# A change to a kernel

A Trainium2 kernel in Tile. Each change is traced through the code before it is run; then its result is given, and at the end why.

## The inputs

From the reference program:

~~~python
D_MODEL = 2048
BATCH = 1
SEQ = 256
DEPTH = 2
N_MIXERS = 2
N_LAYERS_A = (DEPTH + N_MIXERS - 1) // N_MIXERS
N_LAYERS_B = DEPTH // N_MIXERS
CHUNK = 64
EPS = 1e-6
A_HEADS = 8
A_DV = D_MODEL // A_HEADS
A_DK = A_DV // 2
A_QK = A_HEADS * A_DK
A_V = A_HEADS * A_DV
A_IN = 2 * A_QK + 2 * A_V + 4 * A_HEADS
B_EXPAND = 128
B_HEADS = D_MODEL // B_EXPAND
B_DK = B_EXPAND
B_DV = D_MODEL // B_HEADS
B_F = B_HEADS * B_DK
B_V = B_HEADS * B_DV
B_IN = 3 * B_F + 2 * B_V
D_FF = 5504
CONV_W = 3
kernel_name = "hybrid_mlstm_hgrn2_convglu_encoder"
_drawn_inputs = setup_inputs
def setup_inputs(seed: int = 0) -> dict:
    key = jax.random.key(seed)
    ks = jax.random.split(key, 20)
    f32 = jnp.float32
    nrm = lambda k, shape, scale: jax.random.normal(k, shape, f32) * scale
    i_bias = -3.0 + 0.1 * jax.random.normal(ks[0], (N_LAYERS_A, 2, A_HEADS), f32)
    f_bias = jnp.linspace(3.0, 6.0, A_HEADS, dtype=f32) + 0.1 * jax.random.normal(ks[1], (N_LAYERS_A, 2, A_HEADS), f32)
    b_gate = jnp.stack([i_bias[:, 0], f_bias[:, 0], i_bias[:, 1], f_bias[:, 1]], axis=1).reshape(N_LAYERS_A, 4 * A_HEADS)
    return {
        "x": jax.random.normal(ks[2], (BATCH, SEQ, D_MODEL), f32),
        "norm_mix_g": 1.0 + nrm(ks[3], (DEPTH, D_MODEL), 0.02),
        "norm_ffn_g": 1.0 + nrm(ks[4], (DEPTH, D_MODEL), 0.02),
        "mlstm_w_in": nrm(ks[5], (N_LAYERS_A, D_MODEL, A_IN), D_MODEL ** -0.5),
        "mlstm_b_gate": b_gate,
        "mlstm_head_g": 1.0 + nrm(ks[6], (N_LAYERS_A, A_V), 0.02),
        "mlstm_w_out": nrm(ks[7], (N_LAYERS_A, A_V, D_MODEL), A_V ** -0.5),
        "hgrn_w_in": nrm(ks[8], (N_LAYERS_B, D_MODEL, B_IN), D_MODEL ** -0.5),
        "hgrn_lb": nrm(ks[9], (DEPTH, B_F), 0.5),
        "hgrn_head_g": 1.0 + nrm(ks[10], (N_LAYERS_B, B_V), 0.02),
        "hgrn_w_out": nrm(ks[11], (N_LAYERS_B, B_V, D_MODEL), B_V ** -0.5),
        "ffn_w_up": nrm(ks[12], (DEPTH, D_MODEL, 2 * D_FF), D_MODEL ** -0.5),
        "ffn_conv_w": nrm(ks[13], (DEPTH, CONV_W, D_FF), CONV_W ** -0.5),
        "ffn_conv_b": nrm(ks[14], (DEPTH, D_FF), 0.02),
        "ffn_w_down": nrm(ks[15], (DEPTH, D_FF, D_MODEL), D_FF ** -0.5),
        "final_g": 1.0 + nrm(ks[16], (D_MODEL,), 0.02),
    }
def setup_inputs(seed=0):
    import zlib
    import numpy as np
    out = dict(_drawn_inputs(seed))
    spreads = {}
    factors = {'mlstm_head_g': 3.77,
     'hgrn_head_g': 21.318,
     'ffn_conv_b': 3.556,
     'final_g': 8.444,
     'norm_ffn_g': 3.522}
    for name, (base, spread) in spreads.items():
        noise = np.random.default_rng([zlib.crc32(name.encode()), seed]).standard_normal(out[name].shape)
        drawn = base * np.exp(spread * noise) if base else spread * noise
        out[name] = __import__('jax').numpy.asarray(drawn.astype(out[name].dtype))
    for name, factor in factors.items():
        out[name] = (out[name] * factor).astype(out[name].dtype)
    return out
~~~

## The kernel

This version passes the check below. Parts that the changes do not touch are left out, as marked.

~~~python
from contextlib import ExitStack
import numpy as np
import concourse.bass as bass
import concourse.tile as tile
from concourse import mybir
F32 = mybir.dt.float32
F32R = mybir.dt.float32r
I32 = mybir.dt.int32
AF = mybir.ActivationFunctionType
ALU = mybir.AluOpType
PSUM = bass.MemoryType.PSUM
P = 128
T = 256
D = 2048
KT = D // P
FT = 5504 // P
FA = 22
FB = FT - FA
AH = 8
BH = 16
EPS = 1e-6
QSCALE = 128 ** -0.5
BIG = 1.0e4
NEG = -3.0e38
_COLS = [
    ("mix_g", 2 * KT), ("ffn_g", 2 * KT), ("a_head_g", KT), ("b_head_g", KT),
    ("lb", 2 * KT), ("b_gate", 1), ("conv_b", 2 * FT), ("conv_w", 2 * 3 * FT),
]
OFF, _n = {}, 0
for _name, _w in _COLS:
    OFF[_name] = _n
    _n += _w
NPP = _n
STEP = 1.9
SPREAD = 2.4
LOOK = 3
RAW = 3
WB = 4
MORE = 2
MIX = 5
LEAD = 48
TEMP = 3
GATES = 4 * AH
SEVEN = (0, 1, 2, 3, 4, 5, 6, 7, 8), (0, 1, 2, 3, 4, 5, 6, 7)
STORED = 2 * (len(SEVEN[0]) + len(SEVEN[1]))
BY_TRANSFERS = (9, 25.0), (17, 29.5)
FIRST = 13, 9
START = 26.0, 62.0
SCRATCH = 4096
SEVEN_MIX = (2, 4, 6)
QUAD = 32
LEVELS = (1, 2, 4, 8, 16, 32, 64)
FINE = 5
C_ID, C_LV = 0, 128
NKEPT = C_LV + FINE * QUAD
C_MF, C_MB, C_SUM = 0, 256, 512
NCST = NKEPT + C_SUM + 128
def trunk_kernel(ctx, tc, xT, x_d, fg_d, pp_d, cst_d, w_gate, w_first, w_aq, w_ak, w_av, w_ao, w_aout, w_ao2,
                 w_bq, w_bv, w_bg, w_bout, w_bo2, w_up, w_d0, w_d1, out, mscr, tscr):
    nc = tc.nc
    act, dve, pool, pe = nc.scalar, nc.vector, nc.gpsimd, nc.tensor
    keep = ctx.enter_context(tc.tile_pool(name="keep", bufs=1))
    wpool = ctx.enter_context(tc.tile_pool(name="wpool", bufs=1))
    ev = ctx.enter_context(tc.tile_pool(name="ev", bufs=1))
    psm = ctx.enter_context(tc.tile_pool(name="psm", bufs=4, space=PSUM))
    psa = ctx.enter_context(tc.tile_pool(name="psa", bufs=4, space=PSUM))
    pp = keep.tile([P, NPP], F32, name="pp")
    cst = keep.tile([P, NKEPT], F32, name="cst")
    ones = keep.tile([P, T], F32, name="ones")
    pad = keep.tile([P, 8], F32, name="pad")
    hmx = keep.tile([P, 2], F32, name="mhalf")
    hm = keep.tile([P, 2, D], F32, name="hm")
    ident = cst[:, C_ID:C_ID + P]
    def col(name, i):
        o = OFF[name] + i
        return pp[:, o:o + 1]
    def aux(name):
        return psa.tile([P, 512], F32, tag="aux", name=name)
    class Side:
        def __init__(self):
            self.now, self.jobs, self.behind = 0.0, [], []
        def push(self, gen, behind=False):
            (self.behind if behind else self.jobs).append([gen, self.now])
        def step(self, job):
            try:
                job[1] = self.now + (next(job[0]) or STEP)
            except StopIteration:
                (self.jobs if job in self.jobs else self.behind).remove(job)
        def tick(self, dt):
            self.now += dt
            for job in self.jobs + self.behind:
                if job[1] <= self.now:
                    self.step(job)
        def until(self, ready, behind=False):
            while not ready():
                them = self.jobs + self.behind if behind else list(self.jobs)
                assert them
                for job in them:
                    self.step(job)
        def drain(self):
            self.until(lambda: not self.jobs)
    side, held = Side(), []
    class Chunk:
        def __init__(self, kind, src, nk, x, done, before=None, swap=(), first=False, paced=False, hold=False):
            self.swap, self.first, self.paced, self.hold = swap, first, paced, hold
            self.kind, self.src, self.nk, self.x, self.done, self.before = kind, src, nk, x, done, before
            self.width = {"fm": 256, "tm": 512, "st": 512}[kind]
    pin = tc.keep_in_program_order
    turns = dict(w=0)
    def load_raw(src, b0, b1, start=nc.sync.dma_start):
        raw = wpool.tile([P, 2048], F32, tag="raw", bufs=RAW, name="raw")
        start(raw[:, :b1 - b0], src[:, b0:b1])
        return raw
    def split_weights(chunks):
        def parts(r, m, pin=lambda ins: ins, more=None):
            where, bufs = wpool, WB
            if more is not None:
                turns["w"] += 1
                if turns["w"] % 3 == 0:
                    where, bufs = more, MORE
            wh, wl = (where.tile([P, 1024], F32R, tag=n, bufs=bufs, name=n) for n in ("wh", "wl"))
            pin(act.copy(wh[:, :m], r))
            pin(dve.tensor_tensor(wl[:, :m], r, wh[:, :m].bitcast(F32), ALU.subtract))
            return wh, wl
        first, loaded = chunks[0], []
        raws = first.load(loaded, chunks[1])
        for k in range(KT):
            if k == 0:
# ... lines 129 to 133 left out
        for ch in chunks[1:]:
# ... lines 135 to 138 left out
            for b0 in range(0, total, 2048):
                b1 = min(total, b0 + 2048)
                raw = loaded.pop(0) if loaded else load_raw(ch.src, b0, b1, late if ch.paced else nc.sync.dma_start)
                for c0 in range(0, b1 - b0, 1024):
                    m = min(1024, b1 - b0 - c0)
                    at = b0 + c0 if ch is chunks[1] else total
                    if at == 0:
                        first.gate()
                    if at < LOOK * 1024:
                        wh, wl = parts(raw[:, c0:c0 + m], m, pin)
                    elif ch is chunks[2] and b0 == c0 == 0:
                        wh, wl = parts(raw[:, c0:c0 + m], m, first.behind_v)
                    else:
                        wh, wl = parts(raw[:, c0:c0 + m], m)
                    if at == (LOOK - 1) * 1024:
                        first.sums()
                    yield wh, wl, m // ch.width
    def temporary(pool_, name):
        return pool_.tile([P, 1536], F32, tag="avc", bufs=TEMP if pool_.name == "ff" else 2, name=name)
    def split_squares(ch, parts):
        units, raws, kept = (ch.nk + 1) // 2, {}, {}
        side.until(lambda: not ch.waits, True)
        def raw(u):
            if u not in raws and u < units:
                n = 1536 if u in ch.stored else min(2048, 1024 * ch.nk - 2048 * u)
                raws[u] = load_raw(ch.src, 2048 * u, 2048 * u + n)
                if u in ch.stored:
                    kept[u] = temporary(ch.pool, "T")
                    nc.sync.dma_start(kept[u], ch.stored[u][:, 0:1536])
                    nc.sync.dma_start(raws[u][:, 1536:2048], ch.stored[u][:, 1536:2048])
            return raws.get(u)
        def combine(u):
            r, T = raw(u), temporary(ch.pool, "T")
            B11, B22, B21, B12 = (r[:, j * 512:(j + 1) * 512] for j in range(4))
            T2, T3, T4 = (T[:, j * 512:(j + 1) * 512] for j in range(3))
            for x, y, out in ((B12, B22, T3), (B12, B11, B12), (B22, B12, T2), (B21, T2, T4)):
                dve.tensor_tensor(out, x, y, ALU.add)
            kept[u] = T
# ... lines 177 to 187 left out
    def banks():
        return [psm.tile([P, 512], F32, tag="mm", name="mm") for _ in range(2)]
    def squares_by_seven(ch, fetch, ready):
        P1, P6, P7, P5 = psm_ = banks() + banks()
        C11, C12, C21, C22 = psa_ = [aux("pc") for _ in range(4)]
        begun = set()
        held.append(ch)
        def product(ps, x, w, stop, pin=lambda ins: ins):
            (xh, xl), (wh, wl) = x, w
            for i, (a, b) in enumerate(((xh, wh), (xh, wl), (xl, wh))):
                pin(pe.matmul(ps, a, b, start=id(ps) not in begun, stop=stop and i == 2))
                begun.add(id(ps))
        def half(x, t):
            return x[:, t * P:(t + 1) * P], x[:, T + t * P:T + (t + 1) * P]
        def block(p, i):
            return tuple(w[:, i * 512:(i + 1) * 512] for w in p)
        units, last = (ch.nk + 1) // 2, max(ch.seven)
        def tail(u):
            for _ in range(3):
                fetch()
            p, q, r = (ready.pop(0)[:2] for _ in range(3))
            x0, x1, x2 = (ch.x(2 * u + i) for i in range(3))
            ws = ((block(p, 0), block(q, 0), block(r, 0)), (block(q, 1), block(p, 1), block(r, 1)))
            for i in ch.order:
                for x, w in zip((x0, x1, x2), ws[i % 2]):
                    product(psa_[i], half(x, i // 2), w, x is x2, pin)
                ch.bank(psa_[i], i)
# ... lines 215 to 230 left out
            def products(*them):
                for ps, x, w in them:
                    product(ps, x, w, u == last and ps in psm_)
                    side.tick(0.65)
            def piece():
                fetch()
                q = ready.pop(0)[:2]
                return block(q, 0), block(q, 1)
# ... lines 239 to 259 left out
    def stream(chunks):
        pieces = split_weights(chunks)
        ready = []
        def fetch():
            p = next(pieces, None)
            if p is not None:
                ready.append(p)
        for _ in range(LOOK):
            fetch()
        for ch in chunks:
# ... lines 270 to 309 left out
            ch.done(ps)
    def split(dst, src, gcol, pin=lambda ins: ins):
        pin(act.activation(dst[:, 0:T], src, AF.Copy, scale=gcol))
        pin(dve.scalar_tensor_tensor(dst[:, T:2 * T], src, gcol, dst[:, 0:T].bitcast(F32), ALU.mult, ALU.subtract))
    def fm_sum(mp, ps, dst):
        b = mp.tile([P, T], F32, tag="b", bufs=3, name="b")
        act.copy(b, ps[:, T:2 * T])
        dve.tensor_tensor(dst, ps[:, 0:T], b, ALU.add)
    def fm_scaled(mp, ps, R, dst, scale=None):
        fm_sum(mp, ps, dst)
        if scale is None:
            dve.tensor_tensor(dst, dst, R, ALU.mult)
        else:
            dve.scalar_tensor_tensor(dst, dst, scale, R, ALU.mult, ALU.mult)
    def late(dst, src):
        tc.keep_in_program_order(nc.sync.dma_start(dst, src))
    class Norm:
        def __init__(self, gname, goff):
            self.g, self.o = gname, goff
            self.xs, self.rc_, self.R_ = [None] * KT, None, None
        def take(self, k, src, g=None, *pin):
            self.xs[k] = keep.tile([P, 2 * T], F32R, tag=f"xt{k}", name=f"xt{k}")
            split(self.xs[k], src, col(self.g, self.o + k) if g is None else g, *pin)
        def squares(self, c, pin=lambda ins: ins):
            if c == 0:
                self.ss = ev.tile([P, 2, 4], F32, tag="ss8", bufs=2, name="ss8")
            cs = slice(512 * c, 512 * c + 512)
            for t in range(2):
                square(hm[:, t, cs], self.ss[:, t, c:c + 1], pin)
        def total(self, pin=lambda ins: ins):
            ss = self.ss
            pin(dve.tensor_tensor(ss[:, :, 0:2], ss[:, :, 0:2], ss[:, :, 2:4], ALU.add))
            pin(dve.tensor_tensor(ss[:, :, 0:1], ss[:, :, 0:1], ss[:, :, 1:2], ALU.add))
        def add(self, c):
            self.squares(c)
            side.push(self.turn(c))
        def turn(self, c):
            yield 2.5
            while held:
                yield 1.0
            for k0 in (4 * c, 4 * c + 2):
                self.two(k0, aux("pz"))
                yield 1.0
            if c == 3:
                self.total()
                self.finish()
                self.spread()
        def two(self, k0, pz, pin=lambda ins: ins):
            for k in (k0, k0 + 1):
                for t in range(2):
                    o = (k - k0) * T + t * P
                    pin(pe.transpose(pz[:, o:o + P], hm[:, t, k * P:(k + 1) * P], ident))
            for k in (k0, k0 + 1):
                self.take(k, pz[:, (k - k0) * T:(k - k0 + 1) * T])
        def bank(self, ps, i):
            h = hm[:, i // 2, 512 * (2 + i % 2):512 * (3 + i % 2)]
            dve.tensor_tensor(h, h, ps, ALU.add)
            if i == 3:
                self.add(3)
                return
            if i == 2:
                self.squares(2)
            for k0 in ((0, 2), (8, 10), (4, 6))[i]:
                self.two(k0, psm.tile([P, 512], F32, tag="mm", name="mm"), pin)
        def finish(self):
            sums = [self.ss[:, t, 0:1] for t in range(2)]
            rc = ev.tile([P, 2], F32, tag="rc", bufs=2, name="rc")
            for t in range(2):
                dve.tensor_scalar(rc[:, t:t + 1], sums[t], 1.0 / D, EPS, ALU.mult, ALU.add)
            pool.tensor_tensor(rc, rc, hmx, ALU.pow)
            self.rc_ = rc
        def spread(self):
            dg = ev.tile([P, T], F32, tag="dg", bufs=1, name="dg")
            for t in range(2):
                dve.tensor_scalar(dg[:, t * P:(t + 1) * P], ident, self.rc_[:, t:t + 1], None, ALU.mult)
            pr = aux("pr")
            for t in range(2):
                pe.matmul(pr[:, t * P:(t + 1) * P], ones[:, 0:P], dg[:, t * P:(t + 1) * P], start=True, stop=True)
            self.R_ = ev.tile([P, T], F32, tag="R", bufs=2, name="R")
            act.copy(self.R_, pr[:, 0:T])
        @property
        def R(self):
            side.until(lambda: self.R_ is not None)
            return self.R_
        @property
        def rc(self):
            side.until(lambda: self.rc_ is not None)
            return self.rc_
        def x(self, k):
            side.until(lambda: self.xs[k] is not None)
            return self.xs[k]
    class FinalNorm:
        def begin(self, mp):
            small = mp.tile([P, 64], F32, name="fss")
            self.ss = small[:, 0:8].rearrange("p (a b) -> p a b", a=2)
            self.rc = small[:, 8:10]
        def load(self):
            self.g = [keep.tile([P, 512], F32, tag=f"xt{c}", name=f"fg{c}") for c in range(4)]
            side.push(self.loads(), True)
        def loads(self):
            for c in range(4):
                yield 9.0
                tc.keep_in_program_order(pool.dma_start(self.g[c], fg_d[:, c * 512:(c + 1) * 512].broadcast_to([P, 512])))
        def add(self, c):
            cs = slice(512 * c, 512 * c + 512)
            for t in range(2):
                square(hm[:, t, cs], self.ss[:, t, c:c + 1])
            side.push(self.scale(c))
        def scale(self, c):
            cs = slice(512 * c, 512 * c + 512)
            yield 3.0
            for t in range(2):
                dve.tensor_tensor(hm[:, t, cs], hm[:, t, cs], self.g[c], ALU.mult)
                yield 2.0
            if c == 1:
                ss = self.ss
                dve.tensor_tensor(ss[:, :, 0:1], ss[:, :, 0:1], ss[:, :, 1:2], ALU.add)
                dve.tensor_scalar(self.rc, ss[:, :, 0], 1.0 / D, EPS, ALU.mult, ALU.add)
        def bank(self, ps, i):
            if i == 0:
                side.drain()
            t, c = i // 2, 2 + i % 2
            h, total, rc = hm[:, t, 512 * c:512 * c + 512], self.ss[:, t, c:c + 1], self.rc[:, t:t + 1]
            pin(dve.tensor_tensor(h, h, ps, ALU.add))
            if c == 2:
                sq = keep.tile([P, 512], F32, tag=f"xt{6 + t}", name="sq")
# ... lines 436 to 440 left out
            last = keep.tile([P, 512], F32, tag=f"xt{4 + t}", name="fl")
# ... lines 442 to 448 left out
        def store(self, t):
            rc = self.rc[:, t:t + 1]
            for c in (3, 0, 2, 1):
                v = hm[:, t, 512 * c:512 * c + 512]
                if c < 2:
                    pin(act.activation(v, v, AF.Copy, scale=rc))
                elif c == 2:
                    pin(dve.tensor_scalar(v, v, rc, None, ALU.mult))
                else:
                    pin(dve.scalar_tensor_tensor(v, v, rc, self.g[c], ALU.mult, ALU.mult))
                (nc.scalar if c == 1 else nc.sync).dma_start(out[t, :, 512 * c:512 * c + 512], v)
    def square(src, total, pin=lambda ins: ins):
        jk = ev.tile([P, 512], F32, tag="jk", bufs=1, name="jk")
        pin(act.activation(jk, src, AF.Square, accum_out=total))
    def head_scale(ss, width):
        rs = ev.tile([P, 2], F32, tag="rs", bufs=6, name="rs")
        dve.tensor_scalar(rs, ss, 1.0 / width, EPS, ALU.mult, ALU.add)
        pool.tensor_tensor(rs, rs, hmx, ALU.pow)
        return rs
    def project(wsrc, nk, x, norm):
        def done(c):
            def f_(ps):
                for t in range(2):
                    h = hm[:, t, 512 * c:512 * c + 512]
                    dve.tensor_tensor(h, h, ps[t], ALU.add)
                norm.add(c)
            return f_
        return [Chunk("tm", wsrc(c), nk, x, done(c)) for c in range(4)]
    def slot(j, name, more=None):
        where = keep if j < KT else more
        return where.tile([P, 2 * T], F32R, tag=f"yt{j}", name=f"{name}{j}")
    def token_sums(mp, i, a, b, S, last=None):
        m = 384 if last else 512
        sx = mp.tile([P, 2 * m], F32R, tag=f"sx{i}", name="sx")
        for i, (x, y, op) in enumerate(((a[:, P:T], b[:, P:T], ALU.subtract), (a[:, P:T], a[:, 0:P], ALU.subtract),
                                        (S[:, 0:P], a[:, 0:P], ALU.subtract), (b[:, 0:P], S[:, 2 * P:3 * P], ALU.add))):
            dve.tensor_tensor(S[:, i * P:(i + 1) * P], x, y, op)
        act.copy(sx[:, 0:m], S[:, 0:m])
        dve.tensor_tensor(sx[:, m:2 * m], S[:, 0:m], sx[:, 0:m].bitcast(F32), ALU.subtract)
        if last:
            act.copy(last[0], S[:, m:512])
            dve.tensor_tensor(last[1], S[:, m:512], last[0].bitcast(F32), ALU.subtract)
        return [(sx[:, i * P:(i + 1) * P], sx[:, m + i * P:m + (i + 1) * P]) for i in range(m // P)] + ([last] if last else [])
    def pair(src, nk, c0, x, sums, norm, seven):
        def part(t, c):
            o = 512 * (c0 + c)
            return hm[:, t, o:o + 512]
        def mid(ps):
            P1, P6, P7, P5 = ps
            u = ev.tile([P, 512], F32, tag="jk", bufs=1, name="u")
            act.copy(u, P1)
            dve.tensor_tensor(part(0, 0), part(0, 0), P1, ALU.add)
            dve.tensor_tensor(u, u, P6, ALU.add)
            dve.tensor_tensor(part(0, 1), part(0, 1), P5, ALU.add)
            dve.tensor_tensor(part(0, 1), part(0, 1), u, ALU.subtract)
            dve.tensor_tensor(part(1, 1), part(1, 1), P5, ALU.add)
            dve.tensor_tensor(u, u, P7, ALU.subtract)
            pool.tensor_tensor(part(1, 0), part(1, 0), u, ALU.add)
            pool.tensor_tensor(part(1, 1), part(1, 1), u, ALU.subtract)
        def done(ps):
            for i in (0, 2, 1, 3):
                h = part(i // 2, i % 2)
                dve.tensor_tensor(h, h, ps[i], ALU.add)
            if norm is not None:
                add(c0)
                side.push(second())
        def add(c):
            (norm.squares if ch.later else norm.add)(c)
        def second():
            yield 3.0
            add(c0 + 1)
# ... lines 520 to 522 left out
        return ch
    def prepare_by_transfers(todo, period):
        def unit(src, dst, left):
            late(dst, src)
            T2, T3, T4, T1 = (dst[:, j * 512:(j + 1) * 512] for j in range(4))
            B11, B12 = src[:, 0:512], src[:, 1536:2048]
            yield 12.0
            for out, in_ in ((T3, B12), (T1, B11), (T2, T3), (T4, T2)):
                tc.keep_in_program_order(pool.dma_start(out, in_, accum_op=ALU.add))
                if out is not T3:
                    yield 14.0
            left.pop()
        for job in todo:
            while held:
                yield 1.0
            side.push(unit(*job), True)
            yield period
    def prepare(mp, todo, start, period):
        loaded = []
        def load(i):
            if i < len(todo):
                n = ("wh", "wl")[i % 2]
                r = [mp.tile([P, 1024], F32, tag=n, bufs=MORE, name=f"p{n}") for _ in range(2)]
                for j in range(2):
                    late(r[j], todo[i][0][:, j * 1024:(j + 1) * 1024])
                loaded.append(r)
        yield start
        load(0)
        for i, (_, dst, left) in enumerate(todo):
            yield period / 2
            load(i + 1)
            B11, B22, B21, B12 = (loaded[i][j // 2][:, j % 2 * 512:(j % 2 + 1) * 512] for j in range(4))
            for x, y, out in ((B12, B22, B22), (B12, B11, B12), (B11, B22, B11), (B21, B11, B21)):
                dve.tensor_tensor(out, x, y, ALU.add)
                yield period / 8
            for j in range(2):
                nc.sync.dma_start(dst[:, j * 1024:(j + 1) * 1024], loaded[i][j])
            left.pop()
    def mixed(w, w2, x, norm, close):
        c0, _, _, c3 = project(lambda c: w[c // 3], KT, x, norm)
        op, SX, first = ExitStack(), {}, c0.done
        def sums(u):
            side.until(lambda: u in SX)
            return SX[u]
        two = pair(w2, KT, 1, x, sums, norm, SEVEN_MIX)
        def token():
            for i, u in enumerate(SEVEN_MIX):
                f = temporary(two.pool, "f")
                for j in range(2):
                    y = x(2 * u + j).bitcast(F32)
                    dve.tensor_tensor(f[:, j * T:(j + 1) * T], y[:, 0:T], y[:, T:2 * T], ALU.add)
                SX[u] = token_sums(two.pool, i, f[:, 0:T], f[:, T:2 * T], f[:, 2 * T:4 * T])
                yield 5.0
        def done(ps):
            side.drain()
            close()
            two.pool = op.enter_context(tc.tile_pool(name="op", bufs=1))
            two.pool.tile([P, LEAD], F32, name="lead")
            first(ps)
            side.push(token())
        c0.done, c3.before = done, op.close
        return [c0, two, c3]
    def mlstm(norm, nxt):
        YT = [None] * KT
        H = 64
        stack, startup = ExitStack(), ExitStack()
        sp = startup.enter_context(tc.tile_pool(name="sp", bufs=1))
        gx = sp.tile([P, KT + KT * T], F32, name="gx")
        wg = sp.tile([P, KT * GATES], F32, name="wg")
        gw = wg.rearrange("p (k c) -> p k c", k=KT)
        hx = gx[:, KT:].rearrange("p (k t) -> p k t", k=KT)
        box = {}
        def load(loaded, follower):
            raws = [keep.tile([P, 512], F32, tag=f"yt{k}", name=f"raw{k}") for k in range(KT)]
            def w(k):
                pin(nc.sync.dma_start(raws[k], w_first[:, k * 512:(k + 1) * 512]))
            def x(q, a, b):
                q.dma_start(gx[:, a:b], xT[:, a:b])
            x(nc.scalar, 0, KT + T)
            x(nc.scalar, KT + T, KT + 2 * T)
            w(0)
            w(1)
            for k in range(2, KT, 2):
                pin(nc.sync.dma_start(gx[:, KT + k * T:KT + (k + 2) * T], xT[:, KT + k * T:KT + (k + 2) * T]))
                w(k)
                w(k + 1)
            late(wg, w_gate)
            for b in (0, 2048):
                r = wpool.tile([P, 2048], F32, tag="raw", bufs=RAW, name="raw")
                loaded.append(r)
                for c in (0, 1024):
                    late(r[:, c:c + 1024], follower.src[:, b + c:b + c + 1024])
            for c in range(2):
                for t in range(2):
                    late(hm[:, t, c * 1024:(c + 1) * 1024], x_d[t, :, c * 1024:(c + 1) * 1024])
            late(cst, cst_d[:, 0:NKEPT])
            late(pp, pp_d)
            return raws
        def first_x(k, pin=None):
            if pin is not None:
                norm.take(k, hx[:, k], gx[:, k:k + 1], pin)
            return norm.xs[k]
        def begin():
            c = stack.enter_context(tc.tile_pool(name="cols", bufs=1))
            box["cc"] = c.tile([P, 2, H], F32, name="cc")
            box["emn"] = c.tile([P, 2, H], F32, name="emn")
            masks = box["masks"] = c.tile([P, NCST - NKEPT], F32, name="masks")
            late(masks, cst_d[:, NKEPT:])
            box["segs"] = [
                (0, 256, 0, 0, 0, masks[:, C_MF:C_MF + 256]),
# ... lines 633 to 636 left out
            mp = box["mp"] = stack.enter_context(tc.tile_pool(name="ml", bufs=1))
            box["V"] = [mp.tile([P, 2, 2, 258], F32R, name=name) for name in ("Vh", "Vl")]
            for i, v in enumerate(box["V"]):
                for t in range(2):
                    pool.tensor_copy(v[:, t, :, 256:258], pad[:, 4 * i:4 * i + 4].rearrange("p (a b) -> p a b", a=2))
        def gates(gs):
            with tc.tile_pool(name="gt", bufs=1) as gp:
                R = norm.R
                gz = gp.tile([P, T], F32, name="gz")
                pg = aux("pg")
                pe.matmul(pg[:, 0:T], box["masks"][:, C_SUM:C_SUM + P], gs, start=True, stop=True)
                dve.tensor_tensor(gz, pg[:, 0:T], R, ALU.mult)
                dve.tensor_scalar(gz, gz, col("b_gate", 0), None, ALU.add)
                xf = gp.tile([H, T], F32, tag="xf", name="xf")
                e = gp.tile([H, T], F32, name="e")
                u = gp.tile([H, T], F32, tag="u", name="u")
                l = gp.tile([H, T], F32, tag="l", name="l")
                lf = gp.tile([H, T], F32, name="lf")
# ... lines 655 to 664 left out
                B = gp.tile([H, T], F32, tag="l", name="B")
# ... lines 666 to 672 left out
                C = gp.tile([H, T + 2], F32, name="C")
                M = gp.tile([H, T + 2], F32, tag="u", name="M")
                m = gp.tile([H, T], F32, tag="xf", name="m")
                dve.tensor_tensor(C[:, 1:T + 1], gz[0:H], B, ALU.subtract)
                dve.tensor_tensor(C[f_, 0:1], lf[f_, 0:1], B[f_, 0:1], ALU.subtract)
                dve.tensor_tensor(C[b_, T + 1:T + 2], lf[b_, T - 1:T], B[b_, T - 1:T], ALU.subtract)
                scan(M[f_, 0:T + 1], C[f_, 0:T + 1], C[f_, 0:T + 1], NEG, ALU.max, ALU.max)
                scan(M[b_, T + 1:0:-1], C[b_, T + 1:0:-1], C[b_, T + 1:0:-1], NEG, ALU.max, ALU.max)
                dve.tensor_tensor(m, B, M[:, 1:T + 1], ALU.add)
                pool.dma_start(mscr, M[:, 1:T + 1])
                def turn():
                    pt = aux("pt")
                    for t in range(2):
                        pe.transpose(pt[:, t * H:(t + 1) * H], C[:, 1 + t * P:1 + (t + 1) * P], ident[0:H, 0:H])
                        pe.transpose(pt[:, P + t * H:P + (t + 1) * H], m[:, t * P:(t + 1) * P], ident[0:H, 0:H])
                    act.copy(box["cc"], pt[:, 0:P].rearrange("p (a b) -> p a b", a=2))
                    act.activation(box["emn"], pt[:, P:2 * P].rearrange("p (a b) -> p a b", a=2), AF.Exp, scale=-1.0)
                turn()
        def two_parts(ps, name, scale=None):
            z = box["mp"].tile([P, T], F32, tag="qk", bufs=2, name="qk")
            zs = box["mp"].tile([P, 2 * T], F32R, tag=name, bufs=2, name=name)
            fm_scaled(box["mp"], ps, norm.R, z, scale)
            act.copy(zs[:, 0:T], z)
            dve.tensor_tensor(zs[:, T:2 * T], z, zs[:, 0:T].bitcast(F32), ALU.subtract)
            return zs
        def weights(hd):
            mp, cc = box["mp"], box["cc"]
            Mb = mp.tile([P, 2, T], F32, tag="Mb", bufs=2, name="Mb")
            for dr in range(2):
                r = dr * 32 + hd
                pool.dma_start(Mb[:, dr], mscr[r:r + 1].broadcast_to([P, T]))
            W = mp.tile([P, 768], F32, tag="W", bufs=2, name="W")
            for lo, hi, s, dr, t0, mk in box["segs"]:
                cs = cc[:, s, dr * 32 + hd:dr * 32 + hd + 1]
                dve.scalar_tensor_tensor(W[:, lo:hi], Mb[:, dr, t0:t0 + hi - lo], cs, mk, ALU.subtract, ALU.max)
            act.activation(W, W, AF.Exp, scale=-1.0)
            return W
        def head(st, j):
# ... lines 711 to 713 left out
            S = aux("S")
# ... lines 715 to 719 left out
            Wh = mp.tile([P, 768], F32R, tag="Wh", bufs=2, name="Wh")
            Wl = mp.tile([P, 768], F32R, tag="Wl", bufs=2, name="Wl")
# ... lines 722 to 724 left out
            y = mp.tile([P, 2, T], F32, tag="y", bufs=2, name="y")
            for t, dr, terms in ((0, 0, ((0, 0),)), (0, 1, ((384, 0), (512, 1))),
# ... lines 727 to 731 left out
                rd = mp.tile([P, 1], F32, tag="rd", bufs=4, name="rd")
# ... lines 733 to 740 left out
            ss = mp.tile([P, 2], F32, tag="ss", bufs=2, name="ss")
            for t in range(2):
                jk = ev.tile([P, 512], F32, tag="jk", bufs=1, name="jk")
# ... lines 744 to 764 left out
        for pr in range(AH // 2):
            st = dict(pr=pr, y=[None, None], W=[None, None])
            def done_v(ps, pin=lambda ins: ins, st=st):
                Vh, Vl = box["V"]
                for t in range(2):
                    v, sc = ps[t].rearrange("p (a b) -> p a b", a=2), norm.rc[:, t:t + 1]
                    pin(act.activation(Vh[:, t, :, 0:256], v, AF.Copy, scale=sc))
                    pin(dve.scalar_tensor_tensor(Vl[:, t, :, 0:256], v, sc, Vh[:, t, :, 0:256].bitcast(F32),
                                                 ALU.mult, ALU.subtract))
                st["V"] = (Vh, Vl)
            def done_q(ps, st=st):
                st["q"] = [two_parts(ps[j], "q", QSCALE) for j in range(2)]
                for j in range(2):
                    st["W"][j] = weights(2 * st["pr"] + j)
            def done_k(ps, st=st):
                st["k"] = [two_parts(ps[j], "k") for j in range(2)]
                for j in range(2):
                    side.push(head(st, j))
            def done_o(ps, st=st):
                sg = box["mp"].tile([P, 2, 512], F32, tag="sg", bufs=1, name="sg")
                for t in range(2):
                    act.activation(sg[:, t], ps[t], AF.Sigmoid, scale=norm.rc[:, t:t + 1])
                st["sg"] = sg
                side.push(finish(st))
            def gate():
                pin(dve.tensor_tensor(gw, gw, gx[:, 0:KT].unsqueeze(2).broadcast_to([P, KT, GATES]), ALU.mult))
            def sums():
                for c in range(4):
                    norm.squares(c, pin)
                norm.total(pin)
            def done_first(ps, done_v=done_v):
                pq = aux("pq")
                for k in range(KT):
                    o = k % 4 * GATES
                    pin(pe.matmul(pq[o:o + GATES, 0:T], gw[:, k], hx[:, k], start=k < 4, stop=k >= KT - 4))
                gs = ev.tile([P, T], F32, tag="gs", name="gs")
                act.copy(gs, pq[:, 0:T])
                startup.close()
                begin()
                norm.finish()
                done_v(ps, note)
                side.push(start(gs))
            last = {}
            def note(ins):
                last[ins.ins.engine] = ins.ins.name
                return pin(ins)
            def behind_v(ins):
                tc.add_manual_dep(ins.ins, last[ins.ins.engine],
                                  mybir.DependencyInfo(mybir.DependencyClass.NoSync, mybir.DependencyReason.DATA),
                                  reason="order")
                return ins
            def start(gs):
                yield 6.0
                norm.spread()
                yield 1.0
                gates(gs)
# ... lines 821 to 828 left out
        def yx(k):
            side.until(lambda: YT[k] is not None)
            return YT[k]
        return chunks + mixed(w_aout, w_ao2, yx, nxt, stack.close)
    def hgrn(norm, nxt):
        YT = [None] * KT
        stack = ExitStack()
        box = {}
        def begin():
            mp = box["mp"] = stack.enter_context(tc.tile_pool(name="hg", bufs=1))
            box["turn"] = 0
            lb = box["lb"] = mp.tile([P, KT], F32, name="lb")
            oml = box["oml"] = mp.tile([P, KT], F32, name="oml")
            t0 = mp.tile([P, 2, KT], F32, name="t0")
            t1 = mp.tile([P, KT], F32, name="t1")
# ... lines 844 to 855 left out
        def blocks(z, h, a, b):
            v = z[:, 0:2 * (T + h)].rearrange("k (p x) -> k p x", p=2)[:, :, a:b]
            return v.rearrange("k p (m j) -> k m p j", j=2 * h)[:, :, :, 0:h]
        def gview(g, n, start, h):
            v = g[:, start:start + 2 * (n - 1)].rearrange("k (p x) -> k p x", p=2)[:, :, 0::2]
            return v.rearrange("k p m -> k m p").unsqueeze(3).broadcast_to([P, n // 2, 2, h])
        def take(hd, what, ps):
            mp = box["mp"]
            st = heads[hd]
            if what == 0:
                st["q"] = mp.tile([P, T], F32, tag="q", bufs=2, name="q")
                fm_scaled(mp, ps, norm.R, st["q"], box["oml"][:, hd:hd + 1])
                st["QK"] = mp.tile([P, 1152], F32, tag="QK", bufs=2, name="QK")
                st["G"] = mp.tile([P, 768], F32, tag="G0", bufs=2, name="G")
# ... lines 870 to 872 left out
            QZ, KZ, G = st["QK"][:, 0:512], st["QK"][:, 512:1024], st["G"]
            z = mp.tile([P, T], F32, tag="z", bufs=2, name="z")
# ... lines 875 to 883 left out
            else:
                st["ks"] = mp.tile([P, T], F32, tag="ks", bufs=2, name="ks")
                pool.tensor_tensor(st["ks"], KZ[:, 0:T], KZ[:, T:2 * T], ALU.add)
                side.push(head(hd))
        def head(hd):
# ... lines 889 to 892 left out
            QZ, KZ = st["QK"][:, 0:640], st["QK"][:, 512:1152]
            q, ks, G = st["q"], st["ks"], st["G"]
            AT = mp.tile([P, 4, P], F32, tag="AT", bufs=2, name="AT")
            AD = mp.tile([P, 2, QUAD], F32, tag="AD", bufs=2, name="AD")
            def gather(h):
                i = box["turn"] % (4 + MIX)
                box["turn"] += 1
                if i < 4:
                    m = keep.tile([P, 2, T], F32, tag=f"yt{KT - 4 + i}", name=f"kq{i}")
                else:
                    m = mp.tile([P, 2, T], F32, tag="kq", bufs=MIX, name="kq")
                for j, z in enumerate((KZ, QZ)):
                    dve.tensor_copy(m[:, j].rearrange("k (m p j) -> k m p j", p=2, j=h), blocks(z, h, 0, T))
                return m[:, 0], m[:, 1]
            def product(pd, k, q, n, at):
                for b in range(8):
                    o, c, t = b % 4 * QUAD, b // 4 * pd.shape[1] // 2, at(b)
                    c += t % P if pd.shape[1] == T else 0
                    pe.matmul(pd[o:o + QUAD, c:c + n], k[:, b * QUAD:(b + 1) * QUAD], q[:, t:t + n], start=True, stop=True)
            def both(ps):
                return ps.rearrange("p (a b) -> p a b", a=2)
# ... lines 914 to 918 left out
            for li, h in enumerate(LEVELS):
# ... lines 920 to 922 left out
                if h < 64:
                    ms.append(gather(2 * h))
                    n //= 2
                    G2 = mp.tile([P, 3 * n], F32, tag=f"G{h}", bufs=2, name="G2")
                    pool.tensor_tensor(G2, G[:, 0:6 * n:2], G[:, 1:6 * n:2], ALU.mult)
                    G = G2
                else:
                    st["done"] = True
                yield step
            pa, pd = aux("pa"), aux("pd")
            pe.matmul(pa[:, 2 * P:3 * P], KZ[:, 0:P], QZ[:, T + P:2 * T], start=True, stop=True)
            pe.matmul(pa[:, 3 * P:4 * P], KZ[:, T + P:2 * T], QZ[:, 0:P], start=True, stop=True)
            product(pa[:, 0:T], *ms[6], 64, lambda b: (b // 2 ^ 1) * 64)
            product(pa[:, 0:T], *ms[5], QUAD, lambda b: (b ^ 1) * QUAD)
# ... lines 937 to 953 left out
            y = mp.tile([P, T], F32, tag="y", bufs=4, name="y")
            ss = mp.tile([P, 2], F32, tag="ss", bufs=2, name="ss")
# ... lines 956 to 960 left out
            for t in range(2):
                jk = ev.tile([P, 512], F32, tag="jk", bufs=1, name="jk")
# ... lines 963 to 984 left out
        for qd in range(BH // 4):
            four = dict()
            def done_v(ps, four=four):
                four["V"] = box["mp"].tile([P, 2, 512], F32, tag="V", bufs=1, name="V")
                for t in range(2):
                    act.activation(four["V"][:, t], ps[t], AF.Copy, scale=norm.rc[:, t:t + 1])
            def done_g(ps, four=four, qd=qd):
                sg = four["sg"] = box["mp"].tile([P, 2, 512], F32, tag="sg", bufs=1, name="sg")
                for t in range(2):
                    act.activation(sg[:, t], ps[t], AF.Sigmoid, scale=norm.rc[:, t:t + 1])
                    dve.scalar_tensor_tensor(sg[:, t], ps[t], norm.rc[:, t:t + 1], sg[:, t], ALU.mult, ALU.mult)
                side.push(finish(qd, four))
            for i in range(6):
                if i == 3:
                    chunks.append(Chunk("tm", w_bv[qd], KT, norm.x, done_v))
                def done_i(ps, i=i, qd=qd):
                    for f in range(2):
                        r = 2 * i + f
                        take(4 * qd + r // 3, r % 3, ps[f])
# ... lines 1004 to 1008 left out
        def yx(k):
            side.until(lambda: YT[k] is not None)
            return YT[k]
        return chunks + mixed(w_bout, w_bo2, yx, nxt, stack.close)
    def ffn(layer, norm, nxt):
        stack = ExitStack()
        box = dict(n=STORED * layer)
        chunks, pairs, todo = [], [], []
        def begin():
            box["mp"] = stack.enter_context(tc.tile_pool(name="ff", bufs=1))
            box["mp"].tile([P, LEAD], F32, name="lead")
            for ch in pairs:
                ch.pool = box["mp"]
            if isinstance(nxt, FinalNorm):
                nxt.begin(box["mp"])
        def done_up(f, i, GT, SX, seven):
            def go(ps):
                mp, R = box["mp"], norm.R
                avc = temporary(mp, "avc")
                a, v, c = (avc[:, j * T:(j + 1) * T] for j in range(3))
                for z, p in ((a, ps[0]), (v, ps[1])):
                    act.copy(z, p[:, T:2 * T])
                    dve.tensor_tensor(z, p[:, 0:T], z, ALU.add)
                av = avc[:, 0:2 * T].rearrange("p (a b) -> p a b", a=2)
                dve.tensor_tensor(av, av, R.unsqueeze(1).broadcast_to([P, 2, T]), ALU.mult)
                cw = [col("conv_w", (layer * 3 + w) * FT + f) for w in range(3)]
                act.activation(c, a, AF.Identity, bias=col("conv_b", layer * FT + f), scale=cw[1])
                dve.scalar_tensor_tensor(c[:, 1:T], a[:, 0:T - 1], cw[0], c[:, 1:T], ALU.mult, ALU.add)
                dve.scalar_tensor_tensor(c[:, 0:T - 1], a[:, 1:T], cw[2], c[:, 0:T - 1], ALU.mult, ALU.add)
                act.activation(c, c, AF.Gelu)
                dve.tensor_tensor(c, c, v, ALU.mult)
                g = slot(i, "g", mp)
                act.copy(g[:, 0:T], c)
                dve.tensor_tensor(g[:, T:2 * T], c, g[:, 0:T].bitcast(F32), ALU.subtract)
                GT.append(g)
                if i % 2 and i // 2 in seven:
                    n = seven.index(i // 2)
                    z = GT[i - 1][:, P:T], GT[i - 1][:, T + P:2 * T]
                    SX[i // 2] = token_sums(mp, n, box["c"], c, avc[:, 0:2 * T], z)
                box["c"] = c
            return go
        for part, (f0, nf) in enumerate(((0, FA), (FA, FB))):
            GT, SX, seven = [], {}, SEVEN[part]
            def prep(part=part, nf=nf):
                if part == 0:
                    begin()
                n = BY_TRANSFERS[layer][0]
                jobs = todo[n:n + FIRST[layer]] if part == 0 else todo[n + FIRST[layer]:]
                start = 18.0 if part else START[layer]
                side.push(prepare(box["mp"], jobs, start, (nf * 10.4 - start - 8.0) / len(jobs)), True)
            for i in range(nf):
                chunks.append(Chunk("fm", w_up[layer, f0 + i], KT, norm.x, done_up(f0 + i, i, GT, SX, seven),
                                    prep if i == 0 else None,
                                    swap=(0, 2) if part and i == 0 else (3,) if f0 + i == 1 else (), paced=True,
                                    hold=part == 1 and i == 0))
            for c0, src in ((0, w_d0[layer][:, f0 * 1024:(f0 + nf) * 1024]), (2, w_d1[layer][:, f0 * 1024:(f0 + nf) * 1024])):
                ch = pair(src, nf, c0, lambda k, GT=GT: GT[k], lambda u, SX=SX: SX[u], nxt if part else None, seven)
                ch.waits = []
                for u in seven:
                    ch.stored[u] = tscr[box["n"]]
                    ch.waits.append(True)
                    todo.append((src[:, 2048 * u:2048 * (u + 1)], tscr[box["n"]], ch.waits))
                    box["n"] += 1
                pairs.append(ch)
                chunks.append(ch)
            if part and isinstance(nxt, FinalNorm):
                pairs[-2].before = nxt.load
                pairs[-1].bank, pairs[-1].order = nxt.bank, range(4)
            elif part:
                pairs[-2].later = True
                pairs[-1].bank, pairs[-1].order = nxt.bank, (0, 2, 1, 3)
        return chunks, stack.close, lambda: side.push(prepare_by_transfers(todo[:BY_TRANSFERS[layer][0]], BY_TRANSFERS[layer][1]), True)
    pool.memset(ones, 1.0)
    pool.memset(hmx, -0.5)
# ... lines 1083 to 1085 left out
    for i in range(90):
        o = i % 4 * QUAD
        pe.matmul(idle[o:o + QUAD, 0:53], ones[:, 0:QUAD], ones[:, 0:53], start=True, stop=True)
    n0, n1, n2, n3 = Norm("mix_g", 0), Norm("ffn_g", 0), Norm("mix_g", KT), Norm("ffn_g", KT)
    nf = FinalNorm()
    chunks = mlstm(n0, n1)
    c, close0, chunks[6].before = ffn(0, n1, n2)
# ... lines 1093 to 1095 left out
    def swap():
        close0()
        b()
    c[0].before = swap
    d, close1, c[1].before = ffn(1, n3, nf)
    chunks += c + d
    stream(chunks)
    close1()
def _cols(w, width):
    K, N = w.shape
    v = w.reshape(K // P, P, N // width, width).transpose(2, 1, 0, 3)
    return np.ascontiguousarray(v).reshape(N // width, P, (K // P) * width)
def _pcol(v):
    return np.asarray(v).reshape(-1, P).T
def _constants():
    c = np.zeros((P, NCST), np.float32)
    s, t = np.arange(P)[:, None], np.arange(P)[None, :]
    c[:, C_ID:C_ID + P] = s == t
    for i, r in enumerate((0, 64, 32, 96)):
        for h in range(AH):
            c[i * AH + h:P:4 * AH, NKEPT + C_SUM + r + h] = 1.0
    c[:, NKEPT + C_MF:NKEPT + C_MF + P] = np.where(s > t, BIG, 0.0)
    c[:, NKEPT + C_MB + P:NKEPT + C_MB + 2 * P] = np.where(s < t, BIG, 0.0)
    for i, h in enumerate(LEVELS[:FINE]):
        same = (s // (2 * h) == t // (2 * h)) & (s // h != t // h)
        c[:, C_LV + i * QUAD:C_LV + (i + 1) * QUAD] = same[:QUAD, :QUAD][np.arange(P) % QUAD]
    return c
def layout(x, norm_mix_g, norm_ffn_g, mlstm_w_in, mlstm_b_gate, mlstm_head_g, mlstm_w_out, hgrn_w_in, hgrn_lb,
           hgrn_head_g, hgrn_w_out, ffn_w_up, ffn_conv_w, ffn_conv_b, ffn_w_down, final_g):
    A = np.asarray
    wa, wb = A(mlstm_w_in)[0], A(hgrn_w_in)[0]
    bg = np.zeros((P, 1), np.float32)
    for i, r in enumerate((0, 64, 32, 96)):
        bg[r:r + AH, 0] = A(mlstm_b_gate)[0, i * AH:(i + 1) * AH]
    down = A(ffn_w_down).reshape(2, FT, P, 4, 512)
    def squares(v):
        m = len(v) // 2
        w = v[:2 * m].reshape(m, 2, P, 2, 512)
        w = np.stack([w[:, 0, :, 0], w[:, 1, :, 1], w[:, 1, :, 0], w[:, 0, :, 1]], axis=2)
        w = w.transpose(1, 0, 2, 3).reshape(P, m * 2048)
        return np.ascontiguousarray(np.concatenate([w, v[2 * m:].transpose(1, 0, 2, 3).reshape(P, -1)], axis=1))
    def outer(w):
        return np.ascontiguousarray(_cols(w, 512)[[0, 3]]), squares(w.reshape(KT, P, 4, 512)[:, :, 1:3])
# ... lines 1139 to 1161 left out
def build(nc, ins, out_shape=(2, P, D), **kw):
    ap = {k: nc.dram_tensor("in_" + k, a.shape, mybir.dt.from_np(a.dtype), kind="ExternalInput").ap()
          for k, a in ins.items()}
    out = nc.dram_tensor("out", out_shape, F32, kind="ExternalOutput").ap()
    mscr = nc.dram_tensor("mscr", (64, T), F32, kind="Internal").ap()
    tscr = nc.dram_tensor("tscr", (2 * STORED, P, 2048), F32, kind="Internal").ap()
    with tile.TileContext(nc, schedule_with_timeline_sim=True) as tc:
        with ExitStack() as ctx:
            trunk_kernel(ctx, tc, ap["xT"], ap["x"], ap["fg"], ap["pp"], ap["cst"], ap["w_gate"], ap["w_first"],
                         ap["w_aq"], ap["w_ak"], ap["w_av"],
                         ap["w_ao"], ap["w_aout"], ap["w_ao2"], ap["w_bq"], ap["w_bv"], ap["w_bg"],
                         ap["w_bout"], ap["w_bo2"], ap["w_up"], ap["w_d0"], ap["w_d1"], out, mscr, tscr, **kw)
def kernel(**inputs):
    import concourse.bacc as bacc
    from concourse.bass_utils import run_bass_kernel_spmd
    ins = layout(**inputs)
    nc = bacc.Bacc("TRN2", target_bir_lowering=False, num_devices=1, dynamic_dma_scratch_size=SCRATCH)
    build(nc, ins)
    r = run_bass_kernel_spmd(nc, [{"in_" + k: a for k, a in ins.items()}], core_ids=[0])
    got = r.results[0]["out"]
    return np.ascontiguousarray(got).reshape(1, T, D)
~~~

## The check

Each version is built for the chip and then run in the instruction-level simulator with its race detector on. The run must end, and the outputs must be finite and agree with the reference within bounds. A version can fail by a data race, a semaphore race, a deadlock, NaN or inf, wrong values, a read of memory that it has not written, or a refusal by the build. The simulator fills memory that was never written with NaN and refuses most reads of bytes that still belong to an earlier tile. Tile gives a tile its slot at its first write; tiles of one tag take their slots in the order in which the code first writes them, while other ready work may be reordered; a deadlock over slots is found when the kernel is built.

## Change 1, to the kernel above

~~~diff
--- before.py
+++ after.py
@@ -42,6 +42,7 @@
 TEMP = 3
 GATES = 4 * AH
 SEVEN = (0, 1, 2, 3, 4, 5, 6, 7, 8), (0, 1, 2, 3, 4, 5, 6, 7)
+EARLY = 16.0
 STORED = 2 * (len(SEVEN[0]) + len(SEVEN[1]))
 BY_TRANSFERS = (9, 25.0), (17, 29.5)
 FIRST = 13, 9
@@ -546,17 +547,21 @@
                 for j in range(2):
                     late(r[j], todo[i][0][:, j * 1024:(j + 1) * 1024])
                 loaded.append(r)
+        begun = side.now + start
+        def at(n):
+            return max(0.1, begun + n * period - side.now)
         yield start
         load(0)
         for i, (_, dst, left) in enumerate(todo):
-            yield period / 2
+            B11, B22, B21, B12 = (loaded[i][j // 2][:, j % 2 * 512:(j % 2 + 1) * 512] for j in range(4))
+            for j, (x, y, out) in enumerate(((B12, B22, B22), (B12, B11, B12), (B11, B22, B11), (B21, B11, B21))):
+                yield at(i + 0.5 + 0.1 * j)
+                dve.tensor_tensor(out, x, y, ALU.add)
+            yield at(i + 0.9)
             load(i + 1)
-            B11, B22, B21, B12 = (loaded[i][j // 2][:, j % 2 * 512:(j % 2 + 1) * 512] for j in range(4))
-            for x, y, out in ((B12, B22, B22), (B12, B11, B12), (B11, B22, B11), (B21, B11, B21)):
-                dve.tensor_tensor(out, x, y, ALU.add)
-                yield period / 8
+            yield at(i + 1.2)
             for j in range(2):
-                nc.sync.dma_start(dst[:, j * 1024:(j + 1) * 1024], loaded[i][j])
+                late(dst[:, j * 1024:(j + 1) * 1024], loaded[i][j])
             left.pop()
     def mixed(w, w2, x, norm, close):
         c0, _, _, c3 = project(lambda c: w[c // 3], KT, x, norm)
@@ -1055,7 +1060,7 @@
                 n = BY_TRANSFERS[layer][0]
                 jobs = todo[n:n + FIRST[layer]] if part == 0 else todo[n + FIRST[layer]:]
                 start = 18.0 if part else START[layer]
-                side.push(prepare(box["mp"], jobs, start, (nf * 10.4 - start - 8.0) / len(jobs)), True)
+                side.push(prepare(box["mp"], jobs, start, (nf * 10.4 - start - EARLY) / (len(jobs) + 0.2)), True)
             for i in range(nf):
                 chunks.append(Chunk("fm", w_up[layer, f0 + i], KT, norm.x, done_up(f0 + i, i, GT, SX, seven),
                                     prep if i == 0 else None,
~~~

### Trace

1. The diff in order.
 - Hunk 1 adds the constant `EARLY = 16.0`, used only in the pacing formula.
 - Hunk 2 changes `prepare`. It adds `begun` and `at(n)`, giving absolute instead of relative yields. The slicing into `B11, B22, B21, B12` and the four adds move ahead of `load(i + 1)`. The stores to `dst` (a `tscr` entry in DRAM) follow a further yield and go through `late` instead of plain `nc.sync.dma_start`. Buffers touched are tags `wh`/`wl` of pool "ff" (`bufs=MORE`, 2) and `tscr`.
 - Hunk 3 changes the period to `(nf * 10.4 - start - EARLY) / (len(jobs) + 0.2)`.
 - No shape, PSUM bank or new tile is involved.

2. Names and values. `late(dst, src)` is defined in the enclosing function as `tc.keep_in_program_order(nc.sync.dma_start(dst, src))`, so the argument order matches. `at` closes over `begun` and `period`, both set before its first call. `begun = side.now + start` runs at the generator's first step. `step` does `next(job[0]) or STEP`, so a yield of zero would become 1.9, but `max(0.1, ...)` never gives zero or a negative number. The `j` of the new loop is separate from the generator expression's `j`, which is consumed at once by the unpacking. These close.

3. Is `loaded[i]` present when the slices are taken? `load(0)` comes before the loop. In trip 0 the adds fall at 0.5, 0.6, 0.7 and 0.8 periods, `load(1)` at 0.9 and the stores at 1.2. Trip 1 then indexes `loaded[1]`, appended at 0.9. For 13 jobs, trip 12 calls `load(13)`, which the `if i < len(todo)` guard skips, and the last stores fall at 12 + 1.2 = 13.2 periods, matching `len(jobs) + 0.2`. Every index exists.

4. Do slots run out? `load(i)` takes tag `wh` for even i and `wl` for odd i, two tiles each, so one job fills both slots of its tag. Job 2 needs the slots of job 0. `load(2)` is issued in trip 1 at 1.9 periods. Job 0's last readers are its stores, at 1.2. So every accessor of job 0's tiles precedes the first write of job 2's in program order. For a middle pair, job 5 stores at 6.2 and `load(7)` comes at 6.9, again after. In the old order `load(2)` came at the start of trip 1, after job 0's stores too. The slot wait points backward and is satisfiable.

5. Are the adds still correct, with a load now between them and the stores? The operand list is unchanged: B22 = B12+B22, then B12 = B12+B11, then B11 = B11+B22 using the new B22, then B21 = B21+B11. All slices lie inside job i's own two tiles. `load(i + 1)` writes the other tag's tiles, so it cannot overwrite sums waiting to be stored. The adds are fp32 SBUF operands on VectorE over all 128 partitions, which is legal, and Tile tracks the add-to-store dependency. The values are the same as before.

6. Can pinning the stores close a cycle? The store now sits in the program-ordered chain of the sync queue with the paced weight loads (`late if ch.paced`) and the loads of step 4. It waits for four adds issued at least 0.4 period earlier, and those wait for loads issued earlier still. A later raw load queued behind the store is not needed by any of these adds. Every edge (data, slot, pin) runs forward in program order, so the chain can stall the queue but not loop. Queue order is not relied on for the data: the Trainium skill's DMA page says two DMAs through one engine are not ordered and completion needs the semaphore, and Tile generates that wait for the DRAM write and its later read.

7. Can a reader of `tscr` run before its store? `split_squares` begins with `side.until(lambda: not ch.waits, True)`, and `left.pop()` still follows the two stores. So `nc.sync.dma_start(kept[u], ch.stored[u][:, 0:1536])` is issued after the store of that entry. With `behind=True`, `until` steps these jobs regardless of clock; `at` then only recomputes a time and the sequence of operations is unchanged. This closes under any pacing.

8. Does `prepare` still hold "ff" `wh`/`wl` slots when the pair chunks use the same tags through `more`? The call that passes `more` is in left-out lines, so only timing can be weighed. An up chunk ticks about 16 × 0.65 = 10.4; the look-ahead of three 1024-column pieces out of four is 7.8, so the pair's pieces begin about 7.8 before the end of the part.
 - Layer 0 part 0: 22 chunks, 228.8; start 26, 13 jobs, period 186.8/13.2 = 14.15; end 212.8, against 221.0.
 - Layer 0 part 1: 21 chunks, 218.4; start 18, 12 jobs, period 184.4/12.2 = 15.1; end 202.4, against 210.6.
 - Layer 1 part 0: start 62, 9 jobs, period 150.8/9.2 = 16.4; end 212.8.
 - Layer 1 part 1: 8 jobs, period 184.4/8.2 = 22.5; end 202.4.

 In layer 0 part 0 the old relative yields rounded up to ticks: 7.49 to 7.8 and 1.87 to 1.95, about 15.6 per job, ending near 228.8. Absolute times round only once and the reserve grows from 8.0 to `EARLY` = 16.0, so there the new finish is earlier by about 16. The hold on the slots shrinks, leaving some 8 units of margin.

9. Space and lifetime. No tile is added, and both tags keep two slots of 4 KiB each. The "ff" pool closes after the last pair chunk, and step 7's `until` forces every job of that layer to finish before its pair is read. The lists partition `todo`: 9 + 13 + 12 = 34 for layer 0 and 17 + 9 + 8 = 34 for layer 1, equal to `STORED`/1 = 2 × 17.

10. Weighing. No fault was found. The riskiest new access is the pinned store at 1.2 periods, after the other tag's load; it is closed by the alternation `n = ("wh", "wl")[i % 2]` together with `load(i + 2)` falling at 1.9. The remaining doubt is the unseen `more` use, which the earlier finish makes safer. The forecast is that the check is passed.

Verdict before the run: it passes the check (chance of passing: 88 in 100).

### Result

The version passed the check. It also gave the right result on a Trainium2 chip.

## Why change 1 passed

A near version deadlocked:

~~~text
DeadlockException: Deadlock detected!
Tile wh_6317 (needed by I-6319, InstTensorCopy from kernel.py::122) is waiting for a slot of tag 'wh' (without tag= or offset=, a tile's tag is its name) of pool 'ff' (bufs=2); all of that tag's slots are held by pwh_6275, pwh_6276.
Tile T_6488 (needed by I-6489, InstDMACopy from kernel.py::167) is waiting for a slot of tag 'avc' of pool 'ff' (bufs=3); all of that tag's slots are held by T_6314, T_6401, T_6446.
[cut]
~~~

From that version to this one:

~~~diff
--- before.py
+++ after.py
@@ -43,4 +43,5 @@
 GATES = 4 * AH
 SEVEN = (0, 1, 2, 3, 4, 5, 6, 7, 8), (0, 1, 2, 3, 4, 5, 6, 7)
+EARLY = 16.0
 STORED = 2 * (len(SEVEN[0]) + len(SEVEN[1]))
 BY_TRANSFERS = (9, 25.0), (17, 29.5)
@@ -547,18 +548,20 @@
                     late(r[j], todo[i][0][:, j * 1024:(j + 1) * 1024])
                 loaded.append(r)
+        begun = side.now + start
+        def at(n):
+            return max(0.1, begun + n * period - side.now)
         yield start
         load(0)
-        yield 0.5 * period
         for i, (_, dst, left) in enumerate(todo):
             B11, B22, B21, B12 = (loaded[i][j // 2][:, j % 2 * 512:(j % 2 + 1) * 512] for j in range(4))
-            for x, y, out in ((B12, B22, B22), (B12, B11, B12), (B11, B22, B11), (B21, B11, B21)):
+            for j, (x, y, out) in enumerate(((B12, B22, B22), (B12, B11, B12), (B11, B22, B11), (B21, B11, B21))):
+                yield at(i + 0.5 + 0.1 * j)
                 dve.tensor_tensor(out, x, y, ALU.add)
-                yield 0.1 * period
+            yield at(i + 0.9)
             load(i + 1)
-            yield 0.35 * period
+            yield at(i + 1.2)
             for j in range(2):
                 late(dst[:, j * 1024:(j + 1) * 1024], loaded[i][j])
             left.pop()
-            yield 0.25 * period
     def mixed(w, w2, x, norm, close):
         c0, _, _, c3 = project(lambda c: w[c // 3], KT, x, norm)
@@ -1058,5 +1061,5 @@
                 jobs = todo[n:n + FIRST[layer]] if part == 0 else todo[n + FIRST[layer]:]
                 start = 18.0 if part else START[layer]
-                side.push(prepare(box["mp"], jobs, start, (nf * 10.4 - start - 8.0) / (len(jobs) + 0.25)), True)
+                side.push(prepare(box["mp"], jobs, start, (nf * 10.4 - start - EARLY) / (len(jobs) + 0.2)), True)
             for i in range(nf):
                 chunks.append(Chunk("fm", w_up[layer, f0 + i], KT, norm.x, done_up(f0 + i, i, GT, SX, seven),
~~~

It could most easily have broken where `prepare` shares tags `wh` and `wl` of pool "ff" with the weight pieces. A job's two tiles fill both slots of one of the tags (`bufs=MORE`, 2; `wh` for even jobs, `wl` for odd ones) and are freed only by its stores, so, with the stores now pinned, the last jobs should store before a "ff" `wh` or `wl` is first written for a down-projection piece. What keeps this is the pacing: `yield at(i + 1.2)` measured from `begun`, with `- EARLY` in the period, puts the last store nominally 16 units before the part's `nf * 10.4`.

The near version stored in the same order but with relative yields (0.1, 0.35, 0.25 of a period) and only 8.0 in reserve. A job resumes at the first tick at or past its time and counts the next yield from there, so lateness adds up over the jobs. Its message fits: `wh_6317` waits for slots held by `pwh_6275` and `pwh_6276`, tiles of `prepare` not yet released. The T tile named second waits for `avc` slots. The cut message does not show the whole cycle; likely the late store, pinned by `late` behind the blocked DMA to `T_6488`, closes it. Tile's slot rule and the message decide the case.

The trace in hindsight. Step 8 decided it: the shared slots and the finish time. False step: step 6, "so the chain can stall the queue but not loop"; the near version has the same pinned stores and deadlocked at build, so the order of stores against other slot users matters, and only step 8 weighs that. Step 9's count is true, if oddly written: `STORED` is 2 × (9 + 8) = 34 = 2 × 17. Step 8 gave the old version's drift correctly for layer 0 part 0, but its look-ahead and use of `more` rested on left-out lines; the message confirms that `wh` of "ff" is contended. The pass settles that the margin suffices for this build.

To carry over. When a background job shares slots with the main stream and only pacing orders them, compute when its last release is issued, rounding up each relative yield to a tick, against the stream's first request for that slot.
